# A change to a kernel

A Trainium2 kernel in raw Bass. Each change is traced through the code before it is run; then its result is given, and at the end why.

## The inputs

From the reference program:

~~~python
D_MODEL = 1024
BATCH = 1
SEQ = 512
DEPTH = 1
CHUNK = 64
HEAD_DIM = 64
N_HEADS_SB = 8
N_HEADS_CA = 8
D_SB = N_HEADS_SB * HEAD_DIM
D_CA = N_HEADS_CA * HEAD_DIM
D_MIX = D_SB + D_CA
QUERY_BLOCK = 128
LEFT_CHUNKS = 8
BAND = (LEFT_CHUNKS + 1) * CHUNK
REL_CLIP = 128
N_GROUPS = 4
EXPERTS_PER_GROUP = 8
TOP_K = 2
D_EXPERT = 256
LN_EPS = 1e-5
DEEPNORM_ALPHA = (2.0 * DEPTH) ** 0.25
DEEPNORM_BETA = (8.0 * DEPTH) ** -0.25
kernel_name = "hybrid_stickbreak_chunkrel_hmoe_deepnorm"
_drawn_inputs = setup_inputs
def setup_inputs(seed: int = 0) -> dict:
    key = jax.random.key(seed)
    ks = jax.random.split(key, 16)
    f32 = jnp.float32
    d = D_MODEL
    x = jax.random.normal(ks[0], (BATCH, SEQ, d), f32)
    w_in = jax.random.normal(ks[1], (DEPTH, d, 3 * D_SB + 3 * D_CA), f32) * d ** -0.5
    col_scale = jnp.concatenate([
        jnp.ones((2 * D_SB,), f32), jnp.full((D_SB,), DEEPNORM_BETA, f32),
        jnp.ones((2 * D_CA,), f32), jnp.full((D_CA,), DEEPNORM_BETA, f32)])
    w_in = w_in * col_scale
    w_out = jax.random.normal(ks[2], (DEPTH, D_MIX, d), f32) * D_MIX ** -0.5 * DEEPNORM_BETA
    rel_bias = jax.random.normal(ks[3], (DEPTH, N_HEADS_CA, 2 * REL_CLIP + 1), f32) * 0.1
    ln1_g = 1.0 + 0.01 * jax.random.normal(ks[4], (DEPTH, d), f32)
    ln1_b = 0.01 * jax.random.normal(ks[5], (DEPTH, d), f32)
    w_group = jax.random.normal(ks[6], (DEPTH, d, N_GROUPS), f32) * d ** -0.5
    b_group = 0.01 * jax.random.normal(ks[7], (DEPTH, N_GROUPS), f32)
    w_expert = jax.random.normal(ks[8], (DEPTH, N_GROUPS, d, EXPERTS_PER_GROUP), f32) * d ** -0.5
    b_expert = 0.01 * jax.random.normal(ks[9], (DEPTH, N_GROUPS, EXPERTS_PER_GROUP), f32)
    eshape = (DEPTH, N_GROUPS, EXPERTS_PER_GROUP)
    w_gate = jax.random.normal(ks[10], eshape + (d, D_EXPERT), f32) * d ** -0.5
    w_up = jax.random.normal(ks[11], eshape + (d, D_EXPERT), f32) * d ** -0.5 * DEEPNORM_BETA
    w_down = jax.random.normal(ks[12], eshape + (D_EXPERT, d), f32) * D_EXPERT ** -0.5 * DEEPNORM_BETA
    ln2_g = 1.0 + 0.01 * jax.random.normal(ks[13], (DEPTH, d), f32)
    ln2_b = 0.01 * jax.random.normal(ks[14], (DEPTH, d), f32)
    return {"x": x, "w_in": w_in, "w_out": w_out, "rel_bias": rel_bias,
            "ln1_g": ln1_g, "ln1_b": ln1_b, "w_group": w_group, "b_group": b_group,
            "w_expert": w_expert, "b_expert": b_expert, "w_gate": w_gate, "w_up": w_up,
            "w_down": w_down, "ln2_g": ln2_g, "ln2_b": ln2_b}
def setup_inputs(seed=0):
    import zlib
    import numpy as np
    out = dict(_drawn_inputs(seed))
    spreads = {}
    factors = {'rel_bias': 8.0,
     'ln1_g': 4.53,
     'ln1_b': 4.153,
     'b_group': 8.0,
     'b_expert': 8.0,
     'ln2_g': 5.481,
     'ln2_b': 5.744}
    for name, (base, spread) in spreads.items():
        noise = np.random.default_rng([zlib.crc32(name.encode()), seed]).standard_normal(out[name].shape)
        drawn = base * np.exp(spread * noise) if base else spread * noise
        out[name] = __import__('jax').numpy.asarray(drawn.astype(out[name].dtype))
    for name, factor in factors.items():
        out[name] = (out[name] * factor).astype(out[name].dtype)
    return out
~~~

## The kernel

This version passes the check below. Parts that the changes do not touch are left out, as marked.

~~~python
from contextlib import ExitStack
import concourse.bass as bass
from concourse import mybir
F32 = mybir.dt.float32
F32R = mybir.dt.float32r
BF16 = mybir.dt.bfloat16
I32 = mybir.dt.int32
ALU = mybir.AluOpType
ACT = mybir.ActivationFunctionType
AX = mybir.AxisListType
P = 128
NEG = -1e30
BIG = 64.0
FAR = 1 << 20
LN_EPS = 1e-5
ds = bass.ds
def build(nc, x, w_in, w_out, rel_bias, ln1_g, ln1_b, w_group, b_group, w_expert, b_expert,
          w_gate, w_up, w_down, ln2_g, ln2_b, out):
    DEPTH, D, _ = w_in.shape
    S = x.shape[1]
    T = S // P
    KD = D // P
    DH = 64
    D_SB = D // 2
    PAIRS_SB = D_SB // P
    PAIRS = D // P
    HEADS_CA = rel_bias.shape[1]
    REL = rel_bias.shape[2]
    CLIP = REL // 2
    G = w_group.shape[2]
    EG = w_expert.shape[3]
    E = G * EG
    F = w_gate.shape[4]
    FB = F // P
    ALPHA = (2.0 * DEPTH) ** 0.25
    SCALE = DH ** -0.5
    SLOTS = 64
    RING = 6
    EXPERT_ROUNDS = E // RING
    XES = 3
    assert RING % XES == 0 and RING % 2 == 0
    assert DEPTH == 1 and T == 4 and KD == 8 and E == 32 and FB == 2 and PAIRS_SB == 4
    CHUNKS_V = KD
    FIRST_QK = CHUNKS_V
    FIRST_OUT = FIRST_QK + 2 * PAIRS
    CHUNKS = FIRST_OUT + KD
    UNITS = T
    W = [(b + 1) * P for b in range(T)]
    h_dram = nc.dram_tensor("h_rows", [S, D], F32).ap()
    y_dram = nc.dram_tensor("expert_rows", [2 * S, D], F32).ap()
    LINE = S + P - 1
    line_dram = nc.dram_tensor("bias_lines", [HEADS_CA, P, LINE], F32).ap()
    with ExitStack() as ctx:
        base = (nc.sbuf_base + 63) // 64 * 64
        top = [base]
        def at(name, shape, dt, offset):
            return nc.alloc_sbuf_tensor_at(name, shape, dt, offset=offset)
        def size(shape, dt):
            n = 2 if dt == BF16 else 4
            for d in shape[1:]:
                n *= d
            return (n + 31) // 32 * 32
        def sb(name, shape, dt=F32):
            t = at(name, shape, dt, top[0])
            top[0] += size(shape, dt)
            return t
        def sem(name):
            return ctx.enter_context(nc.semaphore(name))
# ... lines 69 to 95 left out
        before = sb("before", [P, P], BF16)
# ... lines 97 to 138 left out
        Z = sb("Z", [P, 2, 2, S])
        L = sb("L", [P, 2, 2, S])
        R = sb("R", [P, 2, S])
# ... lines 142 to 159 left out
        SLOT = (2 * KD * F + FB * D) * 4
        gate_w, up_w, down_w, down_lo = [], [], [], []
        for r in range(RING):
            o = arena + r * SLOT
            gate_w.append(at(f"gate_w{r}", [P, KD, F], F32, o))
            up_w.append(at(f"up_w{r}", [P, KD, F], F32, o + KD * F * 4))
            down_w.append(at(f"down_w{r}", [P, FB, D], F32, o + 2 * KD * F * 4))
            down_lo.append(at(f"down_lo{r}", [P, FB, D], F32R, o + 2 * KD * F * 4))
        last_slot = arena + (RING - 1) * SLOT
        gain2 = at("gain2", [P, D], F32, last_slot)
# ... lines 170 to 172 left out
        hid_both_off = xe_off + XES * D * 4
        hid_both = at("hid_both", [P, 2, FB, 2 * SLOTS], F32R, hid_both_off)
        assert hid_both_off + 4 * FB * SLOTS * 4 <= arena_end
        hT = at("hT", [P, KD, S], F32, arena_end - KD * S * 4)
        first_y = at("first_y", [P, T, D], F32, arena)
        second_y = at("second_y", [P, T, D], F32, arena + T * D * 4)
        bank = ctx.enter_context(nc.psum_tensor("bank", [P, 8, 512], F32))
        SC = bank[:, 0:2, :]
        TR = [bank[:, 2, :], bank[:, 3, :]]
        PQ, PK = bank[:, 4, :], bank[:, 5, :]
        PV = bank[:, 6, :]
        YT = bank[:, 7, :]
        XE = bank[:, 6, :].rearrange("p (c s) -> p c s", c=KD)
        GU = [bank[:, 4 + i, 0:2 * FB * SLOTS].rearrange("p (j s) -> p j s", s=SLOTS) for i in range(2)]
        DN = [bank[:, 2 * i:2 * i + 2, :] for i in range(2)]
# ... lines 188 to 210 left out
        s_vec = sem("s_vec"); s_vec2 = sem("s_vec2")
        s_res = sem("s_res"); s_mean = sem("s_mean"); s_centred = sem("s_centred"); s_sq = sem("s_sq")
        s_sqrt = sem("s_sqrt"); s_rstd = sem("s_rstd"); s_gain = sem("s_gain"); s_h = sem("s_h")
        s_hst = sem("s_hst"); s_hT = sem("s_hT"); s_hTe_act = sem("s_hTe_act"); s_hTe_dve = sem("s_hTe_dve"); s_logit = sem("s_logit")
        s_rw = sem("s_rw")
        s_route = sem("s_route"); s_gexp = sem("s_gexp"); s_eexp = sem("s_eexp")
        s_onehot = sem("s_onehot"); s_rank = sem("s_rank"); s_passes = sem("s_passes")
        s_slots = sem("s_slots"); s_empty = sem("s_empty"); s_lower = sem("s_lower"); s_slotted = sem("s_slotted"); s_idx = sem("s_idx")
        s_xe0 = sem("s_xe0")
        s_w = [sem(f"s_w{r}") for r in range(RING)]
        s_gidx = sem("s_gidx"); s_pidx = sem("s_pidx")
        s_get = [sem(f"s_get{a}") for a in range(XES)]
        s_xeT = sem("s_xeT"); s_xeTs = sem("s_xeTs")
        s_gu = sem("s_gu"); s_silu = sem("s_silu"); s_prod = sem("s_prod")
        s_hid_hi = sem("s_hid_hi"); s_hid = sem("s_hid"); s_dhi = sem("s_dhi"); s_dlo = sem("s_dlo")
        s_dn = sem("s_dn"); s_ya = sem("s_ya"); s_yd = sem("s_yd")
        s_put = [sem("s_put0"), sem("s_put1")]; s_all = sem("s_all")
        s_first = [sem(f"s_first{t}") for t in range(T)]
        s_scaled = sem("s_scaled")
# ... lines 230 to 234 left out
        w_out_v = w_out[0].rearrange("(c p) n -> p c n", p=P)
        w_gate_v = w_gate.rearrange("l g e (p c) f -> p (l g e) (c f)", p=P)
        w_up_v = w_up.rearrange("l g e (p c) f -> p (l g e) (c f)", p=P)
        w_down_v = w_down.rearrange("l g e (b p) d -> p (l g e) b d", p=P)
        y_v = y_dram.rearrange("(k t p) d -> p k t d", k=2, p=P)
        def everywhere(row, n):
            return bass.AP(row.tensor, row.offset, [[0, P], [1, n]])
        def unit(i, o):
            return UNITS * i + o
        slot0_uses = (E + RING - 1) // RING
        STICK, SOFT = "stick-breaking", "softmax"
        ORDER = list(range(T - 1, -1, -1))
        CREDIT_TR, CREDIT_WT, CREDIT_PV = 2, 1, 1
        CREDIT_WLOG, CREDIT_SCAN, CREDIT_Z = 2, 1, 1
        block = ctx.enter_context(nc.Block())
        @block.sync
        def _(sp):
            for t in range(T):
                sp.dma_start(hx[:, t, :], x_v[:, t, :]).then_inc(s_x[t], 16)
            def chunk_free(n):
                if not isinstance(n, int) or n >= 2:
                    sp.wait_ge(s_hi, n - 1)
                    sp.wait_ge(s_lo, n - 1)
# ... lines 258 to 271 left out
            for first_col, first_pair, pairs in ((0, 0, PAIRS_SB), (3 * D_SB, PAIRS_SB, PAIRS - PAIRS_SB)):
# ... lines 273 to 278 left out
                if first_pair == 0:
                    sp.dma_start(gain[:, :], everywhere(ln1_g[0], D)).then_inc(s_vec, 16)
                    sp.dma_start(shift[:, :], everywhere(ln1_b[0], D)).then_inc(s_vec, 16)
                    sp.dma_start(b_route[:, 0:G], everywhere(b_group[0], G)).then_inc(s_rw, 16)
                    sp.dma_start(b_route[:, G:], everywhere(b_expert[0], E)).then_inc(s_rw, 16)
                    with nc.allow_non_contiguous_dma(reason="router weights, once, short rows"):
                        sp.dma_start(w_route[:, :, 0:G], w_group[0].rearrange("(p c) g -> p c g", p=P)
                                     ).then_inc(s_rw, 16)
                        for g in range(G):
                            sp.dma_start(w_route[:, :, G + g * EG:G + (g + 1) * EG],
                                         w_expert[0, g].rearrange("(p c) e -> p c e", p=P)).then_inc(s_rw, 16)
            def expert_matrix(r, e, which):
                one = slice(e, e + 1) if isinstance(e, int) else ds(e, 1)
                if which == 0:
                    sp.dma_start(gate_w[r][:, :, :].rearrange("p c f -> p (c f)"),
                                 w_gate_v[:, one, :].rearrange("p e n -> p (e n)")).then_inc(s_w[r], 16)
                elif which == 1:
                    sp.dma_start(up_w[r][:, :, :].rearrange("p c f -> p (c f)"),
                                 w_up_v[:, one, :].rearrange("p e n -> p (e n)")).then_inc(s_w[r], 16)
                else:
                    sp.dma_start(down_w[r][:, :, :],
                                 w_down_v[:, one, :, :].rearrange("p e b d -> p (e b) d")).then_inc(s_w[r], 16)
            def expert_weights(r, e):
                for which in range(3):
                    expert_matrix(r, e, which)
            for n in range(FIRST_OUT, CHUNKS):
                chunk_free(n)
                sp.dma_start(raw[:, n % 2, :], w_out_v[:, n - FIRST_OUT, :]).then_inc(s_raw[n % 2], 16)
                done = n - FIRST_OUT - 1
                if done == 0:
                    sp.wait_ge(s_pk, PAIRS)
# ... lines 310 to 313 left out
            for m in range(KD - 1, 3 * 4):
                expert_matrix(m // 3, m // 3, m % 3)
            sp.wait_ge(s_mix, T)
            expert_weights(4, 4)
            for t in range(T):
                sp.wait_ge(s_h, t + 1)
                sp.dma_start(h_v[:, t, :], hx[:, t, :]).then_inc(s_hst, 16)
            sp.wait_ge(s_logit, T)
            expert_weights(5, 5)
            def two_before(r, round_):
                sp.wait_ge(s_w[(r - 2) % RING], 48 * round_ + (48 if r >= 2 else 0))
                sp.nop(nofuse=True)
            def refill(r, e):
                sp.wait_ge(s_gu, e + (1 - RING))
                sp.nop(nofuse=True)
                expert_matrix(r, e, 0)
                expert_matrix(r, e, 1)
                sp.wait_ge(s_dn, e + (1 - RING))
                sp.nop(nofuse=True)
                expert_matrix(r, e, 2)
            with sp.Fori(1, EXPERT_ROUNDS) as rd:
                for r in range(RING):
                    two_before(r, rd)
                    refill(r, rd * RING + r)
            for e in range(RING * EXPERT_ROUNDS, E):
                two_before(e % RING, e // RING)
                refill(e % RING, e)
            sp.wait_ge(s_dn, (E // RING - 1) * RING + RING)
            sp.dma_start(gain2[:, :], everywhere(ln2_g[0], D)).then_inc(s_vec2, 16)
            sp.dma_start(shift2[:, :], everywhere(ln2_b[0], D)).then_inc(s_vec2, 16)
            sp.wait_ge(s_passes, 1)
            n_passes = sp.value_load(passes_i[0:1, 0:1], min_val=0, max_val=S // SLOTS)
            with sp.If(n_passes > 1):
                with sp.Fori(1, n_passes) as ps:
                    with sp.Fori(0, E) as e:
# ... lines 349 to 362 left out
        def _(pool):
# ... lines 364 to 379 left out
            def low_part(n, slot):
                pool.wait_ge(s_hi, n + 1)
                nc.gpsimd.tensor_tensor(w_lo[:, slot, :], raw[:, slot, :], w_hi[:, slot, :].bitcast(F32),
                                        ALU.subtract).then_inc(s_lo, 1)
            for n in range(FIRST_QK + 4):
                low_part(n, n % 2)
            def relu(i, o):
                b = ORDER[o]
                u = unit(i, o)
                pool.wait_ge(s_z, u + 1 + CREDIT_Z)
                pool.wait_ge(s_scan, u + CREDIT_SCAN)
                pool.nop(nofuse=True)
                nc.gpsimd.tensor_scalar(R[:, :, 0:W[b]], Z[:, b % 2, :, 0:W[b]], 0.0, None,
                                        ALU.max).then_inc(s_relu, 1)
# ... lines 394 to 402 left out
            def shifted(n, vector=shift):
                t = n % T
                pool.wait_ge(s_gain, n + 1)
                nc.gpsimd.tensor_tensor(hx[:, t, :], hx[:, t, :], vector[:, :], ALU.add).then_inc(s_h, 1)
# ... lines 407 to 414 left out
            def get(a, n, e):
                nc.gpsimd.tensor_copy(idx_get[:, a:a + 1], idx_all[:, 0, ds(e, 1)]).then_inc(s_gidx, 1)
                pool.wait_ge(s_gidx, n + 1)
                pool.nop(nofuse=True)
                pool.indirect_dma_start(
                    out=xe[:, a, :], out_offset=None, in_=h_dram,
                    in_offset=bass.IndirectOffsetOnAxis(ap=idx_get[:, a:a + 1], axis=0), bounds_check=S - 1,
                    oob_is_err=False).then_inc(s_get[a], 16)
            def put(q, n, e):
                nc.gpsimd.tensor_copy(idx_put[:, q:q + 1], idx_all[:, 1, ds(e, 1)]).then_inc(s_pidx, 1)
                pool.wait_ge(s_pidx, n + 1)
                pool.wait_ge(s_yd, n + 1)
                pool.nop(nofuse=True)
                pool.indirect_dma_start(
                    out=y_dram, out_offset=bass.IndirectOffsetOnAxis(ap=idx_put[:, q:q + 1], axis=0),
                    in_=y_rows[0:SLOTS, q, :], in_offset=None, bounds_check=2 * S - 1,
                    oob_is_err=False).then_inc(s_put[q], 16)
            for n in range(XES):
                get(n, n, n)
            def get_again(a, n):
                pool.wait_ge(s_xeT, n - XES + 1)
                pool.nop(nofuse=True)
                get(a, n, n)
            def step(n, r, use, more=True):
                if more:
                    get_again((r + 1) % XES, n + XES + 1)
                if not isinstance(n, int) or n >= 2:
                    pool.wait_ge(s_put[r % 2], 16 * use)
                    pool.nop(nofuse=True)
                put(r % 2, n, n)
# ... lines 445 to 473 left out
        def _(act):
# ... lines 475 to 484 left out
            act.sem_inc(s_yTl, 1)
            def high_part(n, slot, use, used=None):
                act.wait_ge(s_raw[slot], 16 * use + 16)
                if used is not None:
                    act.wait_ge(*used)
                    act.wait_ge(s_lo, n - 1)
                nc.scalar.activation(w_hi[:, slot, :], raw[:, slot, :], ACT.Copy).then_inc(s_hi, 1)
            def turned_x(c):
                act.wait_ge(s_xT, c + 1)
                nc.scalar.activation(xT_hi[:, c, :], bank[:, c, :], ACT.Copy).then_inc(s_xTh, 1)
# ... lines 495 to 510 left out
            def k_high(i):
                act.wait_ge(s_pk, i + 1)
                if not isinstance(i, int) or i > 0:
                    act.wait_ge(s_sc, unit(i, 0))
                for h in range(2):
                    for half in range(2):
                        ins = nc.scalar.activation(k_hi[half * DH:(half + 1) * DH, h, :],
                                                   PK[h * DH:(h + 1) * DH, :], ACT.Copy)
                    ins.then_inc(s_khi, 1)
            def q_high(i):
                act.wait_ge(s_pq, i + 1)
                for h in range(2):
                    own = slice(h * DH, (h + 1) * DH)
                    ins = nc.scalar.activation(q_both[own, h, :], PQ[own, :], ACT.Copy, scale=SCALE)
                ins.then_inc(s_qhi, 1)
# ... lines 526 to 529 left out
            def weights_out(i, o, h=0):
                b, u = ORDER[o], unit(i, o)
                act.wait_ge(s_tr[h], u + 1 + CREDIT_TR)
                act.wait_ge(s_pv[h], u + CREDIT_PV)
                nc.scalar.activation(wT[:, h, 0:W[b]], TR[h][:, 0:W[b]], ACT.Copy).then_inc(s_wT[h], 1)
            def softplus(i, o):
                b, u = ORDER[o], unit(i, o)
                z, l = Z[:, b % 2, :, 0:W[b]], L[:, b % 2, :, 0:W[b]]
                act.wait_ge(s_z, u + 1 + CREDIT_Z)
                act.wait_ge(s_wlog, u + 1)
                nc.scalar.activation(l, z, ACT.Abs).then_inc(s_abs, 1)
                act.wait_ge(s_abs, u + 1)
                nc.scalar.activation(l, l, ACT.Exp, scale=-1.0).then_inc(s_exp, 1)
                act.wait_ge(s_exp, u + 1)
                nc.scalar.activation(l, l, ACT.Ln, bias=1.0).then_inc(s_ln, 1)
            def weights(i, o):
                b, u = ORDER[o], unit(i, o)
                z = Z[:, b % 2, :, 0:W[b]]
                act.wait_ge(s_wlog, u + 1 + CREDIT_WLOG)
                nc.scalar.activation(z, z, ACT.Exp).then_inc(s_p, 1)
            def soft_weights(i, o):
                b, u = ORDER[o], unit(i, o)
                act.wait_ge(s_nmx, u - UNITS * PAIRS_SB + 1)
                for h in range(2):
                    z = Z[:, b % 2, h, 0:W[b]]
                    ins = nc.scalar.activation(z, z, ACT.Exp, bias=nnear[:, b % 2, h:h + 1],
                                               accum_out=psumd[:, b % 2, h:h + 1])
                ins.then_inc(s_p, 1)
            def pair(i, kind, before):
                last = i + (-1)
                if before:
                    weights_out(last, 2)
                    (weights if before == STICK else soft_weights)(last, 3)
                if before:
                    weights_out(last, 3)
                if kind == STICK:
                    softplus(i, 0)
                    softplus(i, 1)
                (weights if kind == STICK else soft_weights)(i, 0)
                ahead = not isinstance(i, int) or i + 1 < PAIRS
                if ahead:
                    high_part(FIRST_QK + 4 + 2 * i, 0, FIRST_QK // 2 + 2 + i, (s_pk, i + 2))
                weights_out(i, 0)
                (weights if kind == STICK else soft_weights)(i, 1)
                if kind == STICK:
                    softplus(i, 2)
# ... lines 576 to 580 left out
                if kind == STICK:
                    softplus(i, 3)
                (weights if kind == STICK else soft_weights)(i, 2)
                if ahead:
                    high_part(FIRST_QK + 5 + 2 * i, 1, FIRST_QK // 2 + 2 + i, (s_pq, i + 2))
# ... lines 586 to 597 left out
            def centre(n):
                t = n % T
                act.wait_ge(s_mean, n + 1)
                nc.scalar.activation(hx[:, t, :], hx[:, t, :], ACT.Identity, bias=nmean[:, n:n + 1]
                                     ).then_inc(s_centred, 1)
                act.wait_ge(s_centred, n + 1)
                if n % T >= 2:
                    act.wait_ge(s_sq, n - 1)
                nc.scalar.activation(squares[:, t % 2, :], hx[:, t, :], ACT.Square,
                                     accum_out=row_sq[:, n:n + 1]).then_inc(s_sq, 1)
            def root(n):
                act.wait_ge(s_sq, n + 1)
                nc.scalar.activation(std[:, n:n + 1], row_sq[:, n:n + 1], ACT.Sqrt, bias=eps[:, 0:1], scale=1.0 / D
                                     ).then_inc(s_sqrt, 1)
            def centre_and_root(first):
                for n in range(first, first + T):
                    centre(n)
                    root(n)
# ... lines 616 to 621 left out
            act.wait_ge(s_route, 3)
            nc.scalar.activation(gexp[:, :, :], gdif[:, :, :], ACT.Exp).then_inc(s_gexp, 1)
            act.wait_ge(s_eexp, 1)
            nc.scalar.activation(eexp[:, :], edif[:, :], ACT.Exp).then_inc(s_eexp, 1)
            act.wait_ge(s_hst, 16 * T)
            act.wait_ge(s_hT, T)
            for t in range(T):
                nc.scalar.activation(hx[:, t, :], hx[:, t, :], ACT.Copy, scale=ALPHA).then_inc(s_scaled, 1)
            def down_high(n, r, use):
                act.wait_ge(s_w[r], 48 * use + 48)
                if not isinstance(n, int) or n >= 1:
                    act.wait_ge(s_dn, n)
                else:
                    act.wait_ge(s_h, T)
                nc.scalar.activation(down_hi[:, :, :], down_w[r][:, :, :], ACT.Copy).then_inc(s_dhi, 1)
            def silu(q, n):
                act.wait_ge(s_gu, n + 1)
                if not isinstance(n, int) or n >= 2:
                    act.wait_ge(s_prod, n - 1)
                nc.scalar.activation(silu_g[:, q, :, :], GU[q][:, 0:FB, :], ACT.Silu).then_inc(s_silu, 1)
            def rows_low(q, n, put_uses):
                act.wait_ge(s_dn, n + 1)
                if not isinstance(n, int) or n >= 2:
                    act.wait_ge(s_put[q], 16 * put_uses)
                nc.scalar.activation(y_rows[0:SLOTS, q, :].rearrange("p (j n) -> p j n", j=2),
                                     DN[q][SLOTS:2 * SLOTS, :, :], ACT.Copy).then_inc(s_ya, 1)
            def step(n, r, q, use, put_uses, more=True):
                if more:
                    silu(1 - q, n + 1)
                    down_high(n + 1, r, use)
                rows_low(q, n, put_uses)
            act.wait_ge(s_scaled, T)
            down_high(0, 0, 0)
            silu(0, 0)
            for n in range(RING):
                step(n, (n + 1) % RING, n % 2, (n + 1) // RING, n // 2)
            with act.Fori(1, EXPERT_ROUNDS) as rd:
                for r in range(RING):
                    step(rd * RING + r, (r + 1) % RING, r % 2, rd + (r + 1) // RING, rd * (RING // 2) + r // 2)
            for n in range(RING * EXPERT_ROUNDS, E):
                step(n, (n + 1) % RING, n % 2, (n + 1) // RING, n // 2, more=n + 1 < E)
# ... lines 663 to 675 left out
        def _(dve):
# ... lines 677 to 697 left out
            def q_out(i):
                dve.wait_ge(s_qhi, i + 1)
                for h in range(2):
                    own, other = slice(h * DH, (h + 1) * DH), slice((1 - h) * DH, (2 - h) * DH)
                    ins = nc.vector.scalar_tensor_tensor(out=q_both[other, h, :], in0=PQ[own, :], scalar=SCALE,
                                                         in1=q_both[own, h, :].bitcast(F32), op0=ALU.mult,
                                                         op1=ALU.subtract)
                ins.then_inc(s_q, 1)
            def k_out(i):
                for h in range(2):
                    dve.wait_ge(s_khi, 2 * i + (h + 1))
                    own = slice(h * DH, (h + 1) * DH)
                    for half in range(2):
                        ins = nc.vector.tensor_tensor(k_lo[half * DH:(half + 1) * DH, h, :], PK[own, :],
                                                      k_hi[own, h, :].bitcast(F32), ALU.subtract)
                ins.then_inc(s_k, 1)
            k_out(0)
            q_out(0)
            def weights_out(i, o, h=1):
                b, u = ORDER[o], unit(i, o)
                dve.wait_ge(s_tr[h], u + 1 + CREDIT_TR)
                dve.wait_ge(s_pv[h], u + CREDIT_PV)
                nc.vector.tensor_copy(wT[:, h, 0:W[b]], TR[h][:, 0:W[b]]).then_inc(s_wT[h], 1)
            def z_free(u):
                dve.wait_ge(s_tr[1], u + 1)
            def masked(i, o):
                b, u = ORDER[o], unit(i, o)
                dve.wait_ge(s_sc, u + 1)
                z_free(u)
                nc.vector.tensor_tensor(Z[:, b % 2, :, 0:W[b]], SC[:, :, 0:W[b]],
                                        causal[:, S - W[b]:].unsqueeze(1).broadcast_to([P, 2, W[b]]),
                                        ALU.add).then_inc(s_z, 1)
            def later_sum(i, o):
                b, u = ORDER[o], unit(i, o)
                dve.wait_ge(s_ln, u + 1)
                dve.wait_ge(s_relu, u + 1)
                for h in range(2):
                    l, r = L[:, b % 2, h, 0:W[b]][:, ::-1], R[:, h, 0:W[b]][:, ::-1]
                    ins = nc.vector.tensor_tensor_scan(l, l, r, 0.0, ALU.add, ALU.add)
                ins.then_inc(s_scan, 1)
                dve.wait_ge(s_scan, u + 1 + CREDIT_SCAN)
                z = Z[:, b % 2, :, 0:W[b]]
                nc.vector.tensor_tensor(z, z, L[:, b % 2, :, 0:W[b]], ALU.subtract).then_inc(s_wlog, 1)
            def y_out(i, kind):
                for h in range(2):
                    dve.wait_ge(s_pv[h], unit(i + 1, 0) + CREDIT_PV)
                dve.wait_ge(s_yt, i + 1)
                if kind == STICK:
                    nc.vector.tensor_copy(y_pair[:, :, :].rearrange("p t n -> p (t n)"), PV).then_inc(s_y, 1)
                else:
                    dve.wait_ge(s_inv, unit(i + 1, 0) - first_u)
                    nc.vector.tensor_tensor(y_pair[:, :, :].rearrange("p t (h d) -> p t h d", h=2),
                                            PV.rearrange("p (t h d) -> p t h d", t=T, h=2),
                                            pinv[:, :, :].unsqueeze(3).broadcast_to([P, T, 2, DH]),
                                            ALU.mult).then_inc(s_y, 1)
            def pair_out(i):
                dve.wait_ge(s_yt, i + 2)
                nc.vector.tensor_scalar(yT_hi[:, ds(i, 1), :].rearrange("p c s -> p (c s)"), YT, 1.0, None,
                                        ALU.mult).then_inc(s_yTh, 1)
                dve.wait_ge(s_yTh, i + 1)
                nc.vector.tensor_tensor(yT_lo[:, ds(i, 1), :].rearrange("p c s -> p (c s)"), YT,
                                        yT_hi[:, ds(i, 1), :].rearrange("p c s -> p (c s)").bitcast(F32),
                                        ALU.subtract).then_inc(s_yTl, 1)
# ... lines 761 to 763 left out
            def biased(i, o):
                b, u = ORDER[o], unit(i, o)
                dve.wait_ge(s_sc, u + 1)
                z_free(u)
                heads = bias[:, ds(2 * i - 2 * PAIRS_SB, 2), S - W[b]:]
                nc.vector.tensor_tensor(Z[:, b % 2, :, 0:W[b]], SC[:, :, 0:W[b]], heads, ALU.add).then_inc(s_z, 1)
                dve.wait_ge(s_z, u + 1 + CREDIT_Z)
                nc.vector.tensor_reduce(near[:, b % 2, :], Z[:, b % 2, :, 0:W[b]], AX.X, ALU.max).then_inc(s_mx, 1)
                dve.wait_ge(s_mx, u - first_u + 1)
                nc.vector.tensor_scalar(nnear[:, b % 2, :], near[:, b % 2, :], -1.0, None, ALU.mult
                                        ).then_inc(s_nmx, 1)
            def inverse(i, o):
                b, u = ORDER[o], unit(i, o)
                if o == 0:
                    dve.wait_ge(s_y, i + 1)
                dve.wait_ge(s_p, u + 1)
                nc.vector.reciprocal(pinv[:, b, :], psumd[:, b % 2, :]).then_inc(s_inv, 1)
            def pair(i, kind, before):
                scores_out = masked if kind == STICK else biased
                last = i + (-1)
                if before == STICK:
# ... lines 785 to 795 left out
                if kind == STICK:
                    later_sum(i, 0)
                    later_sum(i, 1)
                else:
                    inverse(i, 0)
                weights_out(i, 0)
# ... lines 802 to 804 left out
                if kind == SOFT:
                    inverse(i, 1)
                ahead = not isinstance(i, int) or i + 1 < PAIRS
                if ahead:
                    k_out(i + 1)
                weights_out(i, 1)
                scores_out(i, 3)
                if ahead:
                    q_out(i + 1)
                (later_sum if kind == STICK else inverse)(i, 2)
            pair(0, STICK, None)
            with dve.Fori(1, PAIRS_SB) as i:
# ... lines 817 to 827 left out
            def mean(n):
                dve.wait_ge(s_res, n + 1)
                nc.vector.tensor_scalar(nmean[:, n:n + 1], row_sum[:, n:n + 1], -1.0 / D, None, ALU.mult
                                        ).then_inc(s_mean, 1)
            def scaled(n, vector=gain):
                t = n % T
                dve.wait_ge(s_sqrt, n + 1)
                nc.vector.reciprocal(rstd[:, n:n + 1], std[:, n:n + 1]).then_inc(s_rstd, 1)
                dve.wait_ge(s_rstd, n + 1)
                nc.vector.scalar_tensor_tensor(out=hx[:, t, :], in0=hx[:, t, :], scalar=rstd[:, n:n + 1],
                                               in1=vector[:, :], op0=ALU.mult, op1=ALU.mult).then_inc(s_gain, 1)
            dve.wait_ge(s_vec, 32)
            for t in range(T):
                dve.wait_ge(s_mix, t + 1)
                nc.vector.scalar_tensor_tensor(out=hx[:, t, :], in0=hx[:, t, :], scalar=ALPHA,
                                               in1=bank[:, 2 * t:2 * t + 2, :].rearrange("p b n -> p (b n)"),
                                               op0=ALU.mult, op1=ALU.add, accum_out=row_sum[:, t:t + 1]
                                               ).then_inc(s_res, 1)
                mean(t)
                if t >= 2:
                    scaled(t - 2)
            scaled(T - 2)
            scaled(T - 1)
            for t in range(T):
                dve.wait_ge(s_hT, t + 1)
                nc.vector.tensor_copy(hT[:, KD // 2:, t * P:(t + 1) * P],
                                      bank[:, 2 * t + 1, :].rearrange("p (c s) -> p c s", c=KD // 2)
                                      ).then_inc(s_hTe_dve, 1)
            steps = [0]
            def then(ins):
                steps[0] += 1
                ins.then_inc(s_route, 1)
                dve.wait_ge(s_route, steps[0])
            def across(a, n):
                return a.unsqueeze(2).broadcast_to([P, T, n])
            def iota(n):
                return iota_f[:, 0:n].unsqueeze(1).broadcast_to([P, T, n])
            def first_max(values_, best, index, n):
                then(nc.vector.tensor_tensor(same[:, :, 0:n], values_, across(best, n), ALU.is_equal))
                then(nc.vector.scalar_tensor_tensor(
                    out=cand[:, :, 0:n], in0=same[:, :, 0:n], scalar=-BIG,
                    in1=iota_big[:, 0:n].unsqueeze(1).broadcast_to([P, T, n]), op0=ALU.mult, op1=ALU.add))
                then(nc.vector.tensor_reduce(index, cand[:, :, 0:n], AX.X, ALU.min))
            dve.wait_ge(s_logit, T)
            dve.wait_ge(s_rw, 16 * (3 + G))
            LG = bank[:, 0, 0:T * (G + E)].rearrange("p (t n) -> p t n", t=T)
            then(nc.vector.tensor_tensor(logit[:, :, :], LG, b_route[:, :].unsqueeze(1).broadcast_to([P, T, G + E]),
# ... lines 875 to 907 left out
            RK = bank[:, 1, 0:T * E].rearrange("p (t e) -> p t e", t=T)
# ... lines 909 to 912 left out
            def fill_slots(ps):
                nc.vector.tensor_tensor(
                    at_rank[:, :, :], iota_f[:, :].unsqueeze(1).broadcast_to([P, 2 * T, SLOTS]),
                    rank[:, :, :].rearrange("p k t -> p (k t)").unsqueeze(2).broadcast_to([P, 2 * T, SLOTS]),
                    ALU.is_equal).then_inc(s_slots, 1)
                dve.wait_ge(s_slotted, ps + 1)
                found = bank[0:SLOTS, 7, 0:2 * E].rearrange("p (c e) -> p c e", c=2)
                nc.vector.tensor_scalar(empty[:, :, :], found, 0.0, float(FAR), ALU.is_equal, ALU.mult
                                        ).then_inc(s_empty, 1)
                dve.wait_ge(s_empty, ps + 1)
                nc.vector.scalar_tensor_tensor(out=idx_all[:, :, :], in0=found, scalar=-1.0, in1=empty[:, :, :],
                                               op0=ALU.add, op1=ALU.add).then_inc(s_idx, 1)
# ... lines 925 to 937 left out
            def step(q, n):
                dve.wait_ge(s_xeT, n + 1)
                wait_gu(n)
                nc.vector.tensor_copy(xeT[:, q, :, :], XE).then_inc(s_xeTs, 1)
            def wait_gu(n):
                if not isinstance(n, int) or n >= 2:
                    dve.wait_ge(s_gu, n - 1)
            def finish(q, n):
                dve.wait_ge(s_silu, n + 1)
                if not isinstance(n, int) or n >= 2:
                    dve.wait_ge(s_dn, n - 1)
                nc.vector.tensor_tensor(hid[:, q, :, :], silu_g[:, q, :, :], GU[q][:, FB:, :], ALU.mult
                                        ).then_inc(s_prod, 1)
                dve.wait_ge(s_prod, n + 1)
                nc.vector.tensor_scalar(hid_both[:, q, :, 0:SLOTS], hid[:, q, :, :], 1.0, None, ALU.mult
                                        ).then_inc(s_hid_hi, 1)
                dve.wait_ge(s_hid_hi, n + 1)
                nc.vector.tensor_tensor(hid_both[:, q, :, SLOTS:], hid[:, q, :, :],
                                        hid_both[:, q, :, 0:SLOTS].bitcast(F32), ALU.subtract).then_inc(s_hid, 1)
            def down_low(n, r):
                dve.wait_ge(s_dhi, n + 1)
                nc.vector.tensor_tensor(down_lo[r][:, :, :], down_w[r][:, :, :], down_hi[:, :, :].bitcast(F32),
                                        ALU.subtract).then_inc(s_dlo, 1)
            def rows_out(q, n):
                dve.wait_ge(s_ya, n + 1)
                rows = y_rows[0:SLOTS, q, :].rearrange("p (j n) -> p j n", j=2)
                nc.vector.tensor_tensor(rows, rows, DN[q][0:SLOTS, :, :], ALU.add).then_inc(s_yd, 1)
            def expert_step(n, r, q, left=2):
                if left >= 1:
                    finish(1 - q, n + 1)
                if left >= 2:
                    step(q, n + 2)
                if left >= 1:
                    down_low(n + 1, r)
                rows_out(q, n)
# ... lines 973 to 1015 left out
        def _(pe):
# ... lines 1017 to 1023 left out
            def split_products(dst, a_hi, a_lo, b_hi, b_lo, start, stop):
                nc.tensor.matmul(dst, a_hi, b_hi, start=start, stop=False)
                nc.tensor.matmul(dst, a_lo, b_hi, start=False, stop=False)
                return nc.tensor.matmul(dst, a_hi, b_lo, start=False, stop=stop)
# ... lines 1028 to 1038 left out
            def project(dst, n, slot, cs, done):
                if cs.start == 0:
                    pe.wait_ge(s_lo, n + 1)
                for c in range(KD)[cs]:
                    w = slice(c * P, (c + 1) * P)
                    mm = split_products(dst, w_hi[:, slot, w], w_lo[:, slot, w], xT_hi[:, c, :], xT_lo[:, c, :],
                                        c == 0, c == KD - 1)
                if cs.stop == KD:
                    mm.then_inc(done, 1)
            def project_q(i, part):
                if part == 0 and not (isinstance(i, int) and i == 0):
                    pe.wait_ge(s_q, i)
                project(PQ, FIRST_QK + 1 + 2 * i, 1, slice(2 * part, 2 * part + 2), s_pq)
            def project_k(i, part):
                if part == 0 and not (isinstance(i, int) and i == 0):
                    pe.wait_ge(s_k, i)
                project(PK, FIRST_QK + 2 * i, 0, slice(2 * part, 2 * part + 2), s_pk)
            def scores(i, o):
                b, u = ORDER[o], unit(i, o)
                if o == 0:
                    pe.wait_ge(s_q, i + 1)
                    pe.wait_ge(s_k, i + 1)
                pe.wait_ge(s_z, u + CREDIT_Z)
                for h in range(2):
                    q = q_both[:, h, b * P:(b + 1) * P]
                    nc.tensor.matmul(SC[:, h, 0:W[b]], q, k_hi[:, h, 0:W[b]], start=True, stop=False)
                    mm = nc.tensor.matmul(SC[:, h, 0:W[b]], q, k_lo[:, h, 0:W[b]], start=False, stop=True)
                mm.then_inc(s_sc, 1)
            def turn(i, o):
                b, u = ORDER[o], unit(i, o)
                pe.wait_ge(s_p, u + 1)
                for h in range(2):
                    pe.wait_ge(s_wT[h], u + CREDIT_WT)
                    for j in range(b + 1):
                        keys = slice(j * P, (j + 1) * P)
                        mm = nc.tensor.transpose(TR[h][:, keys], Z[:, b % 2, h, keys], ident[:, :])
                    mm.then_inc(s_tr[h], 1)
            def combine(i, o):
                b, u = ORDER[o], unit(i, o)
                if o == 0:
                    pe.wait_ge(s_y, i + 1)
                for h in range(2):
                    pe.wait_ge(s_wT[h], u + 1 + CREDIT_WT)
                    for j in range(b + 1):
                        v = values[:, j, ds(i * P + h * DH, DH)] if not isinstance(i, int) else \
                            values[:, j, i * P + h * DH:i * P + (h + 1) * DH]
                        mm = nc.tensor.matmul(PV[:, b * P + h * DH:b * P + (h + 1) * DH],
                                              wT[:, h, j * P:(j + 1) * P], v, start=(j == 0), stop=(j == b))
                    mm.then_inc(s_pv[h], 1)
            def turn_y(i):
                pe.wait_ge(s_y, i + 2)
                pe.wait_ge(s_yTl, i + 1)
                for t in range(T):
                    mm = nc.tensor.transpose(YT[:, t * P:(t + 1) * P], y_pair[:, t, :], ident[:, :])
                mm.then_inc(s_yt, 1)
# ... lines 1094 to 1101 left out
            def pair(i, kind, before):
                last = i + (-1)
                ahead = not isinstance(i, int) or i + 1 < PAIRS
                def fill(project_, *parts):
                    for part in parts if ahead else ():
                        project_(i + 1, part)
                scores(i, 0)
# ... lines 1109 to 1147 left out
                    for j in range(2):
                        a = slice(t * P, (t + 1) * P)
                        n = slice(j * 512, (j + 1) * 512)
                        mm = split_products(bank[:, 2 * t + j, :], yT_hi[:, c, a], yT_lo[:, c, a],
                                            w_hi[:, c % 2, n], w_lo[:, c % 2, n], c == 0, c == KD - 1)
                    if c == KD - 1:
                        mm.then_inc(s_mix, 1)
                if c < KD - 1:
                    mm.then_inc(s_oused, 1)
            for t in range(T):
                pe.wait_ge(s_h, t + 1)
                for c in range(KD):
                    mm = nc.tensor.transpose(bank[:, 2 * t + c // 4, c % 4 * P:(c % 4 + 1) * P], hx[:, t, c::KD],
                                             ident[:, :])
                mm.then_inc(s_hT, 1)
            pe.wait_ge(s_rw, 16 * (3 + G))
            for t in range(T):
                pe.wait_ge(s_hTe_act, t + 1)
                pe.wait_ge(s_hTe_dve, t + 1)
                for c in range(KD):
                    mm = nc.tensor.matmul(bank[:, 0, t * (G + E):(t + 1) * (G + E)], hT[:, c, t * P:(t + 1) * P],
                                          w_route[:, c, :], start=(c == 0), stop=(c == KD - 1))
                mm.then_inc(s_logit, 1)
            pe.wait_ge(s_onehot, 1)
            pe.wait_ge(s_const, 6)
            for t in range(T):
                for j in range(t + 1):
                    nc.tensor.matmul(bank[:, 1, t * E:(t + 1) * E], before[:, :] if j == t else ones[:, :],
                                     chosen_b[:, j, :], start=(j == 0), stop=(j == t))
            for t in range(T):
                mm = nc.tensor.matmul(bank[:, 2, 0:E], ones[:, :], chosen_b[:, t, :], start=(t == 0),
                                      stop=(t == T - 1))
            mm.then_inc(s_rank, 1)
            def slots(ps):
                pe.wait_ge(s_slots, ps + 1)
                for j in range(2 * T):
                    mm = nc.tensor.matmul(bank[0:SLOTS, 7, 0:2 * E], at_rank[:, j, :],
                                          ids_at[:, j, :, :].rearrange("p c e -> p (c e)"),
                                          start=(j == 0), stop=(j == 2 * T - 1))
                mm.then_inc(s_slotted, 1)
            slots(0)
            def turn_x(a, n, use):
                pe.wait_ge(s_get[a], 16 * use + 16)
                if not isinstance(n, int) or n > 0:
                    pe.wait_ge(s_xeTs, n)
                    pe.nop(nofuse=True)
                for c in range(KD):
                    mm = nc.tensor.transpose(XE[:, c, :], xe[:, a, c::KD], ident[0:SLOTS, 0:SLOTS])
                mm.then_inc(s_xeT, 1)
            def gate_up(q, n, r, use):
                pe.wait_ge(s_w[r], 48 * use + 48)
                pe.wait_ge(s_xeTs, n + 1)
                if not isinstance(n, int) or n >= 2:
                    pe.wait_ge(s_prod, n - 1)
                for w, first in ((gate_w[r], 0), (up_w[r], FB)):
                    for b in range(FB):
                        for c in range(KD):
                            mm = nc.tensor.matmul(GU[q][:, first + b, :], w[:, c, b * P:(b + 1) * P],
                                                  xeT[:, q, c, :], start=(c == 0), stop=(c == KD - 1))
                mm.then_inc(s_gu, 1)
            def down(q, n, r):
                pe.wait_ge(s_hid, n + 1)
                pe.wait_ge(s_dlo, n + 1)
                if not isinstance(n, int) or n >= 2:
                    pe.wait_ge(s_yd, n - 1)
                for j in range(2):
                    cols = slice(j * 512, (j + 1) * 512)
                    for b in range(FB):
                        nc.tensor.matmul(DN[q][:, j, :], hid_both[:, q, b, :], down_hi[:, b, cols],
                                         start=(b == 0), stop=False)
                        mm = nc.tensor.matmul(DN[q][:, j, :], hid_both[:, q, b, :], down_lo[r][:, b, cols],
                                              start=False, stop=(b == FB - 1))
                mm.then_inc(s_dn, 1)
            pe.wait_ge(s_passes, 1)
            turn_x(0, 0, 0)
            gate_up(0, 0, 0, 0)
            turn_x(1, 1, 0)
            def expert_step(n, r, q, use, round_, left=2):
                if left >= 1:
                    gate_up(1 - q, n + 1, (r + 1) % RING, round_ + (r + 1) // RING)
                if left >= 2:
                    turn_x((r + 2) % XES, n + 2, use)
                down(q, n, r)
            for r in range(RING):
                expert_step(r, r, r % 2, (r + 2) // XES, 0)
            with pe.Fori(1, EXPERT_ROUNDS) as rd:
                for r in range(RING):
                    expert_step(rd * RING + r, r, r % 2, rd * (RING // XES) + (r + 2) // XES, rd)
            for n in range(RING * EXPERT_ROUNDS, E):
                expert_step(n, n % RING, n % 2, (n + 2) // XES, n // RING, left=E - 1 - n)
            n_passes = pe.value_load(passes_i[0:1, 0:1], min_val=0, max_val=S // SLOTS)
            with pe.If(n_passes > 1):
                with pe.Fori(1, n_passes) as ps:
                    slots(ps)
                    with pe.Fori(0, E) as e:
                        n = E * ps + e
                        turn_x(0, n, n - E + (E + XES - 1) // XES)
                        gate_up(0, n, 0, n - E + slot0_uses)
                        down(0, n, 0)
            with pe.Else():
                pe.nop(nofuse=True)
_INS = ["x", "w_in", "w_out", "rel_bias", "ln1_g", "ln1_b", "w_group", "b_group", "w_expert", "b_expert",
        "w_gate", "w_up", "w_down", "ln2_g", "ln2_b"]
def kernel(**inputs):
# ... lines 1252 to 1256 left out
    for name in _INS:
        a = np.ascontiguousarray(inputs[name])
        arrays[f"in_{name}"] = a
        args.append(nc.dram_tensor(f"in_{name}", a.shape, F32, kind="ExternalInput").ap())
    out = nc.dram_tensor("out", arrays["in_x"].shape, F32, kind="ExternalOutput").ap()
# ... lines 1262 to 1264 left out
~~~

## The check

Each version is built for the chip and then run in the instruction-level simulator with its race detector on. The run must end, and the outputs must be finite and agree with the reference within bounds. A version can fail by a data race, a semaphore race, a deadlock, NaN or inf, wrong values, a read of memory that it has not written, or a refusal by the build. The simulator fills memory that was never written with NaN and refuses most reads of bytes that still belong to an earlier tile.

## Change 1, to the kernel above

~~~diff
--- before.py
+++ after.py
@@ -320,8 +320,8 @@
                 sp.dma_start(h_v[:, t, :], hx[:, t, :]).then_inc(s_hst, 16)
             sp.wait_ge(s_logit, T)
             expert_weights(5, 5)
-            def two_before(r, round_):
-                sp.wait_ge(s_w[(r - 2) % RING], 48 * round_ + (48 if r >= 2 else 0))
+            def one_before(r, round_):
+                sp.wait_ge(s_w[(r - 1) % RING], 48 * round_ + (16 if r >= 1 else -32))
                 sp.nop(nofuse=True)
             def refill(r, e):
                 sp.wait_ge(s_gu, e + (1 - RING))
@@ -333,10 +333,10 @@
                 expert_matrix(r, e, 2)
             with sp.Fori(1, EXPERT_ROUNDS) as rd:
                 for r in range(RING):
-                    two_before(r, rd)
+                    one_before(r, rd)
                     refill(r, rd * RING + r)
             for e in range(RING * EXPERT_ROUNDS, E):
-                two_before(e % RING, e // RING)
+                one_before(e % RING, e // RING)
                 refill(e % RING, e)
             sp.wait_ge(s_dn, (E // RING - 1) * RING + RING)
             sp.dma_start(gain2[:, :], everywhere(ln2_g[0], D)).then_inc(s_vec2, 16)
@@ -846,13 +846,16 @@
                 mean(t)
                 if t >= 2:
                     scaled(t - 2)
-            scaled(T - 2)
-            scaled(T - 1)
-            for t in range(T):
+            def half_hT(t):
                 dve.wait_ge(s_hT, t + 1)
                 nc.vector.tensor_copy(hT[:, KD // 2:, t * P:(t + 1) * P],
                                       bank[:, 2 * t + 1, :].rearrange("p (c s) -> p c s", c=KD // 2)
                                       ).then_inc(s_hTe_dve, 1)
+            scaled(T - 2)
+            half_hT(0)
+            scaled(T - 1)
+            for t in range(1, T):
+                half_hT(t)
             steps = [0]
             def then(ins):
                 steps[0] += 1
@@ -1154,20 +1157,25 @@
                         mm.then_inc(s_mix, 1)
                 if c < KD - 1:
                     mm.then_inc(s_oused, 1)
-            for t in range(T):
+            def turn_h(t):
                 pe.wait_ge(s_h, t + 1)
                 for c in range(KD):
                     mm = nc.tensor.transpose(bank[:, 2 * t + c // 4, c % 4 * P:(c % 4 + 1) * P], hx[:, t, c::KD],
                                              ident[:, :])
                 mm.then_inc(s_hT, 1)
-            pe.wait_ge(s_rw, 16 * (3 + G))
-            for t in range(T):
+            def route(t):
                 pe.wait_ge(s_hTe_act, t + 1)
                 pe.wait_ge(s_hTe_dve, t + 1)
                 for c in range(KD):
                     mm = nc.tensor.matmul(bank[:, 0, t * (G + E):(t + 1) * (G + E)], hT[:, c, t * P:(t + 1) * P],
                                           w_route[:, c, :], start=(c == 0), stop=(c == KD - 1))
                 mm.then_inc(s_logit, 1)
+            pe.wait_ge(s_rw, 16 * (3 + G))
+            turn_h(0)
+            for t in range(1, T):
+                turn_h(t)
+                route(t - 1)
+            route(T - 1)
             pe.wait_ge(s_onehot, 1)
             pe.wait_ge(s_const, 6)
             for t in range(T):
@@ -1223,11 +1231,15 @@
             gate_up(0, 0, 0, 0)
             turn_x(1, 1, 0)
             def expert_step(n, r, q, use, round_, left=2):
+                first = isinstance(n, int) and n == 0
+                if first:
+                    down(q, n, r)
                 if left >= 1:
                     gate_up(1 - q, n + 1, (r + 1) % RING, round_ + (r + 1) // RING)
                 if left >= 2:
                     turn_x((r + 2) % XES, n + 2, use)
-                down(q, n, r)
+                if not first:
+                    down(q, n, r)
             for r in range(RING):
                 expert_step(r, r, r % 2, (r + 2) // XES, 0)
             with pe.Fori(1, EXPERT_ROUNDS) as rd:
~~~

### Trace

1. Hunks in order.
   - sync: `two_before` becomes `one_before`. It touches `s_w[(r - 1) % RING]`, with threshold `48 * round_ + (16 if r >= 1 else -32)`. Both call sites change.
   - vector: `half_hT(0)` moves between `scaled(T - 2)` and `scaled(T - 1)`. It touches bank 1, the upper half of `hT`, and `s_hTe_dve`.
   - tensor: transposes and router matmuls are interleaved, and the `s_rw` wait now precedes `turn_h(0)`. This touches banks 0 to 7, `s_hT` and `s_logit`.
   - tensor: in `expert_step` with n = 0, `down` comes before `gate_up` and `turn_x`. This touches DN banks 0 and 1, GU bank 5 and XE bank 6.

2. Who increments `s_w[r]`? `expert_matrix` does `.then_inc(s_w[r], 16)` for each of gate, up and down, so 48 per load of a slot. Round 0 brings every slot to 48 once all three matrices land. After round rd each slot stands at 48*rd + 48.

3. Old wait, rd = 1: r = 2 asked `s_w[0] >= 96`, all six transfers. r = 0 asked `s_w[4] >= 48`, all three transfers of round 0. Each threshold was a full total of everything issued on that semaphore so far, so only one set of increments could meet it.

4. New wait, rd = 1, r = 1: `s_w[0] >= 48 + 16 = 64`. By then `refill(0, 6)` has issued gate and up back to back after `sp.wait_ge(s_gu, 1)`, and down after `sp.wait_ge(s_dn, 1)`. Value range is 48 to 96. Which increments give the 16 beyond 48? The gate, the up, the down, or a mixture of them.

5. Does anything order gate before up before down? The two waits inside `refill` hold the issue of gate and up until the slot is read, and the issue of down until the earlier product is done. Neither waits on a DMA completion. The Trainium skill's DMA page states that two DMAs through one engine are not ordered in their completion, that a DMA spreads over up to 16 engines that finish independently, and that with two in flight on one semaphore an intermediate count does not say which bytes have landed. So 64 can be reached with, for example, 8 engines of gate and 8 of up. The one issuing queue closes nothing.

6. The remaining trips.
   - rd = 1, r = 0: `s_w[5] >= 48 - 32 = 16`. `expert_weights(5, 5)` issued its three transfers consecutively, with total 48. Value 16 is again a part of three concurrent transfers.
   - Middle trip rd = 3, r = 4: `s_w[3] >= 160`, base 144, issued total 192.
   - `EXPERT_ROUNDS` is 32 // 6 = 5, so the loop ends at rd = 4. The tail has e = 30: r = 0, round 5, `s_w[5] >= 208`, issued total 240. e = 31: r = 1, `s_w[0] >= 256`, issued total 288.
   
   Every one of these waits is partial. Has another wait already settled the count? Take r = 0, rd = 1: `s_w[5]` is first awaited in full by `gate_up` of expert 5. Before this point SP has waited only on `s_logit`, which says nothing of it. The ambiguity stays.

7. Does the ambiguous wait let bad data through? The overwritten slot is guarded by `s_gu` and `s_dn` at e - 5: for e = 6, `s_gu >= 1` and `s_dn >= 1`, both after expert 0's products. Consumers still wait for `48 * use + 48`. So no weight value goes wrong; the defect is in the semaphore alone, a wait that different increments can meet.

8. Bank traffic of the router. `turn_h(0)` writes banks 0 and 1 after `s_h >= 1`, which follows the residual read through `s_gain`. `route(0)` writes bank 0 columns 0:36 after `s_hTe_act >= 1` and `s_hTe_dve >= 1`, the two evacuations of t = 0. `turn_h(2)` writes banks 4 and 5, so bank 0 is not touched by later transposes. Router groups in bank 0 run one after another on the tensor queue, so each `start` clears only finished groups. Closed.

9. Could the interleaving lock up? `route(0)` needs `half_hT(0)`, which needs `s_hT >= 1`, given by `turn_h(0)`. `route(1)` needs `half_hT(1)` after `scaled(3)`; that needs `s_sqrt >= 4`, from the scalar engine's centring, which depends on `s_mean`, not on the transposes. `s_rw` reaches 112 from seven DMAs issued before the output projection. The scalar half of the evacuation is in lines left out. No cycle shows in printed code.

10. Is the earlier `hT` write safe? It used to follow `s_sqrt >= 4`; now it follows `s_sqrt >= 3`, while the square of t = 3 may still run into `squares`. Where `squares` lies is in omitted lines, so an overlap cannot be decided. The output projection is finished, because vector has passed `s_mix >= 4`.

11. First `down`. It needs `s_hid >= 1` and `s_dlo >= 1`. Vector's `expert_step` at n = 0 handles `finish(1, 1)` and `down_low(1, ...)`, so the n = 0 work has to sit in its prologue, whose lines are left out. Scalar runs `down_high(0, 0, 0)` and `silu(0, 0)` first, needing only `s_gu >= 1`, already produced. `gate_up(1, ...)` uses other banks and reads `xeT`, not `hid_both`. DN[0] in banks 0 and 1 is free, since routing reads precede `s_hid` on the vector engine. No deadlock appears.

12. Weighing. The partial waits of steps 4 to 6 exist on every schedule, starting at rd = 1, r = 0. The `squares` question is only possible and undecided. The forecast is a semaphore race reported on an `s_w` semaphore at the sync queue's `one_before`.

Verdict before the run: it fails with a semaphore race (chance of passing: 13 in 100).

### Result

The version failed with a semaphore race.

~~~text
SemaphoreRace: SP (I-329) waits for semaphore $185 s_w5 >= 16, which can be met by SP (I-316) (incremented it to 16) and also by SP (I-318) (incremented it to 48): on hardware the wait may pass after either.
~~~

## Trying a fix

Step 6 found it: `s_w5 >= 16` is `one_before` at r = 0, rd = 1, `48 - 32`; I-316 and I-318 are likely two transfers of `expert_weights(5, 5)`. A repair must demand every issued increment of the previous slot, in both threshold arms, which also mends step 4's 64.

~~~diff
--- before.py
+++ after.py
@@ -322,5 +322,5 @@
             expert_weights(5, 5)
             def one_before(r, round_):
-                sp.wait_ge(s_w[(r - 1) % RING], 48 * round_ + (16 if r >= 1 else -32))
+                sp.wait_ge(s_w[(r - 1) % RING], 48 * round_ + (48 if r >= 1 else 0))
                 sp.nop(nofuse=True)
             def refill(r, e):
~~~

At rd = 1 the wait is `s_w[5] >= 48`, then `s_w[0] >= 96`; in the tail 240 and 288, each exactly what has been issued, so no subset meets it. Those transfers are already issued and need nothing later, so no deadlock arises. The moved `half_hT(0)`, whose write may overlap `squares`, and the early first `down` rest partly on left-out lines and could hide a second fault, but passing looks likelier. Chance of passing: 77 in 100.

The patched version passed the check.

The run confirms that full totals close the race; it was not run on a chip. The patch cures the fault for the check but over-orders: a refill waits for all three matrices of the previous slot, giving up the lighter wait and even the overlap `two_before` allowed. "A repair must demand every issued increment" is too strong: by the code, one semaphore per matrix of each slot, awaited in full, would serve too. The doubts about left-out lines were guesses; no hunk was tested alone.

## Why change 1 failed

The Trainium skill's DMA page gives the rule: with several DMAs in flight on one semaphore, an intermediate count does not tell which bytes landed. The old `two_before` also waited on semaphores that three transfers share, but asked for the full total issued. `one_before` asked `s_w5` for 16 of the 48 that `expert_weights(5, 5)` issues, and no wait orders those three transfers among themselves. By the printed code a chip's results would not suffer (not run): the wait only paces issue, and consumers wait for `48 * use + 48`.

On a chip. Only the checker objects to this; by the code and the pages no harm to the result on a chip follows (not run).

The trace in hindsight. The trace's forecast was right: steps 4 to 6 decided it, and step 7 correctly confined the damage to the semaphore. One statement in step 6 is false: "SP has waited only on `s_logit`". SP had also waited on `s_hi`, `s_lo`, `s_pk`, `s_mix` and `s_h`; none of them concerns slot 5's transfers, so the finding stands. Step 11 is also wrong to say that `down_high(0, 0, 0)` and `silu(0, 0)` need "only `s_gu >= 1`": the scalar engine first waits on `s_scaled`, and `down_high(0, 0, 0)` waits on `s_w[0] >= 48` and `s_h >= 4`. None of these waits depends on the moved `down`, so its conclusion is unchanged. Steps 9, 10 and 11 rested partly on left-out lines. The patched version keeps the moved `half_hT`, the interleaved router and the early first `down`, and passes. That settles those doubts, `squares` included, for the simulator only.

To carry over. When a change sets a wait threshold on a DMA semaphore, compare it with the total of all increments that may have arrived by then. A value below that total is safe only if another wait of the same engine has already settled the count, or if each increment left out is ordered after the wait or after the increments that it counts. With several unordered transfers in flight it names no particular transfer, even if the wait is only for pacing.
